# A change to a kernel

A Trainium2 kernel in raw Bass. Each change is traced through the code before it is run; then its result is given, and at the end why.

## The inputs

From the reference program:

~~~python
D_MODEL = 1024
BATCH = 1
SEQ = 1024
DEPTH = 1
HEAD_DIM = 64
NSA_HEADS = 8
NSA_KV_GROUPS = 2
NSA_HPG = NSA_HEADS // NSA_KV_GROUPS
FOX_HEADS = 8
CMP_LEN = 32
CMP_STRIDE = 16
SEL_LEN = 64
N_SEL = 16
WINDOW = 512
Q_BLOCK = 128
N_EXPERT_GROUPS = 4
EXPERTS_PER_GROUP = 8
N_EXPERTS = N_EXPERT_GROUPS * EXPERTS_PER_GROUP
EXPERT_TOP_K = 2
D_EXPERT = D_MODEL // 2
MOE_BLOCK = 128
NORM_EPS = 1e-6
NEG = -1e30
FORCE = 1e9
NSA_W = NSA_HEADS * HEAD_DIM
NSA_KV_W = NSA_KV_GROUPS * HEAD_DIM
FOX_W = FOX_HEADS * HEAD_DIM
IN_SIZES = (NSA_W, 6 * NSA_KV_W, 3 * NSA_HEADS, 3 * FOX_W, FOX_HEADS, 2 * D_MODEL)
D_IN = sum(IN_SIZES)
IN_SPLITS = tuple(int(v) for v in np.cumsum(IN_SIZES)[:-1])
kernel_name = "hybrid_nsa_fox_hmoe_block"
_drawn_inputs = setup_inputs
def setup_inputs(seed: int = 0) -> dict:
    key = jax.random.key(seed)
    ks = jax.random.split(key, 26)
    f32 = jnp.float32
    L = DEPTH
    nrm = lambda k, shape, fan: jax.random.normal(k, shape, f32) * fan ** -0.5
    gain = lambda k: 1.0 + 0.05 * jax.random.normal(k, (L, D_MODEL), f32)
    return {
        "x": jax.random.normal(ks[0], (BATCH, SEQ, D_MODEL), f32),
        "c": jax.random.normal(ks[1], (BATCH, D_MODEL), f32),
        "w_ada": 0.5 * nrm(ks[2], (L, D_MODEL, 6 * D_MODEL), D_MODEL),
        "b_ada": 0.02 * jax.random.normal(ks[3], (L, 6 * D_MODEL), f32),
        "g_pre_mix": gain(ks[4]),
        "g_post_mix": gain(ks[5]),
        "g_pre_ffn": gain(ks[6]),
        "g_post_ffn": gain(ks[7]),
        "w_in": nrm(ks[8], (L, D_MODEL, D_IN), D_MODEL),
        "b_forget": jax.random.uniform(ks[9], (L, FOX_HEADS), f32, 1.0, 6.0),
        "cmp_pe_k": 0.1 * jax.random.normal(ks[10], (L, CMP_LEN, HEAD_DIM), f32),
        "cmp_w1_k": nrm(ks[11], (L, CMP_LEN, HEAD_DIM, HEAD_DIM), CMP_LEN * HEAD_DIM),
        "cmp_w2_k": nrm(ks[12], (L, HEAD_DIM, HEAD_DIM), HEAD_DIM),
        "cmp_pe_v": 0.1 * jax.random.normal(ks[13], (L, CMP_LEN, HEAD_DIM), f32),
        "cmp_w1_v": nrm(ks[14], (L, CMP_LEN, HEAD_DIM, HEAD_DIM), CMP_LEN * HEAD_DIM),
        "cmp_w2_v": nrm(ks[15], (L, HEAD_DIM, HEAD_DIM), HEAD_DIM),
        "w_o_nsa": nrm(ks[16], (L, NSA_W, D_MODEL), NSA_W),
        "w_o_fox": nrm(ks[17], (L, FOX_W, D_MODEL), FOX_W),
        "w_out": nrm(ks[18], (L, D_MODEL, D_MODEL), D_MODEL),
        "w_router_group": nrm(ks[19], (L, D_MODEL, N_EXPERT_GROUPS), D_MODEL),
        "b_router_group": 0.01 * jax.random.normal(ks[20], (L, N_EXPERT_GROUPS), f32),
        "w_router_expert": nrm(ks[21], (L, D_MODEL, N_EXPERTS), D_MODEL),
        "b_router_expert": 0.01 * jax.random.normal(ks[22], (L, N_EXPERTS), f32),
        "w_exp_gate": nrm(ks[23], (L, N_EXPERTS, D_MODEL, D_EXPERT), D_MODEL),
        "w_exp_up": nrm(ks[24], (L, N_EXPERTS, D_MODEL, D_EXPERT), D_MODEL),
        "w_exp_down": nrm(ks[25], (L, N_EXPERTS, D_EXPERT, D_MODEL), D_EXPERT),
    }
def setup_inputs(seed=0):
    import zlib
    import numpy as np
    out = dict(_drawn_inputs(seed))
    spreads = {}
    factors = {'g_post_ffn': 4.124, 'cmp_pe_k': 5.979, 'b_router_group': 3.826, 'b_router_expert': 3.504}
    for name, (base, spread) in spreads.items():
        noise = np.random.default_rng([zlib.crc32(name.encode()), seed]).standard_normal(out[name].shape)
        drawn = base * np.exp(spread * noise) if base else spread * noise
        out[name] = __import__('jax').numpy.asarray(drawn.astype(out[name].dtype))
    for name, factor in factors.items():
        out[name] = (out[name] * factor).astype(out[name].dtype)
    return out
~~~

## The kernel

This version passes the check below. Parts that the changes do not touch are left out, as marked.

~~~python
from contextlib import ExitStack
import concourse.bass as bass
from concourse import mybir
ALU = mybir.AluOpType
ACT = mybir.ActivationFunctionType
AX = mybir.AxisListType
F32 = mybir.dt.float32
F32R = mybir.dt.float32r
I32 = mybir.dt.int32
U32 = mybir.dt.uint32
P = 128
S = 1024
D = 1024
NT = S // P
ND = D // P
HD = 64
NSA_HEADS, NSA_GROUPS, FOX_HEADS = 8, 2, 8
CMP_LEN, CMP_STRIDE = 32, 16
# ... lines 19 to 28 left out
C_GL = 1280
C_QB, C_KB, C_VB = 1304, 1816, 2328
C_F = 2840
C_MG = 2848
N_OVF = 2 * S // (P + 1)
N_COL = N_EXP + N_OVF + 1
Q_SLOTS = 2
class Chain:
    def __init__(self, eng, sem, base=0):
        self.eng, self.sem, self.base, self.n = eng, sem, base, 0
    def link(self, instruction):
        instruction.then_inc(self.sem, 1)
        self.n += 1
        self.eng.wait_ge(self.sem, self.base + self.n)
def allocator(nc, ctx):
    def sb(name, shape, dt=F32, side="left"):
        return ctx.enter_context(nc.sbuf_tensor(name, shape, dt, side=side))
    def ps(name, shape, dt=F32):
        return ctx.enter_context(nc.psum_tensor(name, shape, dt))
    def sem(name):
        return ctx.enter_context(nc.semaphore(name))
    return sb, ps, sem
class Constants:
    def __init__(self, sb):
        self.ident, self.ident_r = sb("ident", [P, P]), sb("ident_r", [P, P], F32R)
        self.ones, self.eps = sb("ones", [P, P]), sb("eps", [P, 1])
        self.csilu = sb("csilu", [P, ND])
def constants(nc, g, d):
    with ExitStack() as ctx:
        sb, ps, sem = allocator(nc, ctx)
# ... lines 59 to 63 left out
        loaded, made, turned, copied, exped, step = (
            sem(n) for n in ("c_loaded", "c_made", "c_turned", "c_copied", "c_exped", "c_step"))
        block = ctx.enter_context(nc.Block())
        @block.sync
        def _(sp):
            sp.dma_start(crow[:, :], d["c"].rearrange("a (k p) -> (a k) p", p=P)).then_inc(loaded, 16)
        @block.gpsimd
        def _(pool):
            pool.memset(g.ident[:, :], 0.0).then_inc(step, 1)
            pool.memset(g.ones[:, :], 1.0).then_inc(step, 1)
            pool.memset(g.eps[:, :], EPS).then_inc(step, 1)
            pool.wait_ge(step, 3)
            pool.affine_select(out=g.ident[:, :], in_=g.ident[:, :], compare_op=ALU.not_equal, fill=1.0,
                               base=0, pattern=[[-1, P]], channel_multiplier=1).then_inc(made, 1)
        @block.tensor
        def _(pe):
            pe.wait_ge(loaded, 16)
            pe.wait_ge(made, 1)
            pe.transpose(cps[:, :], crow[:, :], g.ident[0:ND, 0:ND]).then_inc(turned, 1)
        @block.scalar
        def _(act):
            act.wait_ge(turned, 1)
            act.activation(cexp[:, :], cps[:, :], ACT.Exp, scale=-1.0).then_inc(exped, 1)
        @block.vector
        def _(dve):
            dve.wait_ge(exped, 1)
            chain = Chain(dve, copied)
            chain.link(dve.tensor_copy(ccol[:, :], cps[:, :]))
# ... lines 92 to 133 stand in the diff
                        chain.link(dve.scalar_tensor_tensor(
# ... lines 135 to 202 stand in the diff
                                    tps[s][1][:, :].rearrange("p (k t) -> p k t", t=P)).then_inc(out_d, 1)
        @block.tensor
# ... lines 205 to 210 stand in the diff
                    pe.wait_ge(shifted, i + 1)
                    pe.wait_ge(out_a, i + 1)
                    pe.wait_ge(out_d, i + 1)
                    for k in range(ND):
# ... lines 215 to 226 stand in the diff
        fln = sb("f_ln", [P, NT, FOX_HEADS])
        gexp = sb("gate_exp", [P, NT, NG])
        fT = sb("f_turned", [FOX_HEADS, S])
# ... lines 230 to 245 stand in the diff
        @block.gpsimd
        def _(pool):
            pool.memset(valid[:, :], 1.0).then_inc(made, 1)
            pool.memset(zero[:, :], 0.0).then_inc(made, 1)
            pool.wait_ge(made, 2)
            pool.affine_select(out=valid[:, :], in_=valid[:, :], compare_op=ALU.is_ge, fill=0.0,
                               base=-(CMP_LEN - 1), pattern=[[0, 1]], channel_multiplier=1).then_inc(made, 1)
        @block.tensor
        def _(pe):
            pe.wait_ge(loaded, 48)
            for i in range(NT):
                for k in range(ND):
# ... lines 258 to 263 stand in the diff
            last.then_inc(turned, 1)
        @block.scalar
        def _(act):
            act.wait_ge(multiplied, 1)
            act.activation(gexp[:, :, :], logits[:, :, 0:NG], ACT.Exp, scale=-1.0).then_inc(aexp, 1)
            act.wait_ge(step, 3)
# ... lines 270 to 275 stand in the diff
            dve.wait_ge(aexp, 1)
            chain = Chain(dve, step)
            chain.link(dve.tensor_tensor(f[:, :, :], logits[:, :, NG:],
                                         bf[:, :].unsqueeze(1).to_broadcast([P, NT, FOX_HEADS]), ALU.add))
            chain.link(dve.tensor_scalar(fneg[:, :, :], f[:, :, :], -1.0, None, ALU.mult))
            chain.link(dve.tensor_tensor(fneg[:, :, :], f[:, :, :], fneg[:, :, :], ALU.min))
            chain.link(dve.tensor_scalar_add(gexp[:, :, :], gexp[:, :, :], 1.0))
            chain.link(dve.reciprocal(gates[:, :, :], gexp[:, :, :]))
            dve.wait_ge(aexp, 3)
            chain.link(dve.tensor_scalar(f[:, :, :], f[:, :, :], 0.0, None, ALU.min))
            chain.link(dve.tensor_tensor(fln[:, :, :], f[:, :, :], fln[:, :, :], ALU.subtract))
            dve.wait_ge(made, 3)
            cmp_gates = gates[:, 0, :].rearrange("p (h b) -> p h b", b=3)[:, :, 0]
            chain.link(dve.tensor_scalar(cmp_gates, cmp_gates, valid[:, 0:1], None, ALU.mult))
            dve.wait_ge(turned, 1)
            dve.tensor_tensor_scan(fT[:, 0:512], fps[0][:, :], zero[:, 0:512], 0.0, ALU.add, ALU.add
                                   ).then_inc(turned, 1)
            dve.wait_ge(turned, 2)
            dve.tensor_tensor_scan(fT[:, 512:S], fps[1][:, :], zero[:, 512:S], fT[:, 511:512], ALU.add, ALU.add
                                   ).then_inc(step, 1)
CR_SCORE = 2
CR_TURN = 6
# ... lines 298 to 302 left out
class Unit:
    def __init__(self, h, i, k0, nk, br, first):
        self.h, self.i, self.k0, self.nk, self.br, self.first = h, i, k0, nk, br, first
# ... lines 306 to 310 left out
class AttentionBuffers:
    def __init__(self, nc, ctx, tag):
        sb, ps, sem = allocator(nc, ctx)
        self.tag, self.counts = tag, {}
        self.S = [ps(f"{tag}_S{s}", [P, S]) for s in range(2)]
# ... lines 316 to 327 left out
        self.probs, self.turned = sem(f"{tag}_probs"), sem(f"{tag}_turned")
# ... lines 329 to 333 left out
        self.w_loaded, self.cleared = sem(f"{tag}_w_loaded"), sem(f"{tag}_cleared")
def in_register(eng, a, value):
    if eng.engine not in a.counts:
# ... lines 337 to 339 left out
def attend_pe(pe, g, a, units, t, operands):
    N, C = len(units), n_chunks(units)
    before = [n_chunks(units[:n]) for n in range(N + 1)]
# ... lines 343 to 345 left out
        q, ks, _, mask = operands(u)
# ... lines 347 to 384 left out
    for half in range(2):
# ... lines 386 to 389 left out
def attend_act(act, a, units, t):
    N, C = len(units), n_chunks(units)
    before = [n_chunks(units[:n]) for n in range(N + 1)]
    u0, c0, h0 = t * N, t * (C + Y_CHUNKS), t * C
    def exps(n):
# ... lines 395 to 398 left out
        act.activation(x, x, ACT.Exp, bias=a.low[:, n % 4:n % 4 + 1], scale=-1.0,
                       accum_out=a.rsum[:, n % 4:n % 4 + 1]).then_inc(a.probs, 1)
# ... lines 401 to 414 left out
def attend_dve(dve, a, units, t, bias_of, gated, yT):
    N, C = len(units), n_chunks(units)
    before = [n_chunks(units[:n]) for n in range(N + 1)]
    u0, c0, h0 = t * N, t * (C + Y_CHUNKS), t * C
    def add_bias(n):
# ... lines 420 to 422 left out
        count = in_register(dve, a, c0 + (chunks + CR_TURN))
        dve.wait_ge(a.score_read, CR_SCORE)
        dve.wait_ge(a.turned, count)
        dve.tensor_tensor_reduce(out=a.X[n % 2][:, 0:u.nk], in0=a.S[n % 2][:, 0:u.nk], in1=bias_of(u),
                                 scale=1.0, scalar=3e38, op0=ALU.add, op1=ALU.min,
                                 accum_out=a.low[:, n % 4:n % 4 + 1]).then_inc(a.score_read, 1)
# ... lines 429 to 474 left out
    for half in range(2):
# ... lines 476 to 478 left out
def attend_pool(pool, a, units, t, gate_of):
    N = len(units)
    u0 = t * N
    def guard(n):
        c = slice(n % 4, n % 4 + 1)
        count = in_register(pool, a, u0 + n + 1)
# ... lines 485 to 498 left out
    for half in range(2):
# ... lines 500 to 509 left out
LOW, HIGH = slice(0, HD), slice(HD, P)
# ... lines 511 to 514 left out
    for h, part in enumerate((LOW, HIGH)):
        last = dve.scalar_tensor_tensor(out=q[h][HIGH, :], in0=ps[part, :], scalar=NEG_SCALE,
                                        in1=q[h][LOW, :].bitcast(F32), op0=ALU.mult, op1=ALU.subtract)
    return last
def keys_act(act, ps, k_hi):
    for h, part in enumerate((LOW, HIGH)):
        act.activation(k_hi[h][LOW, :], ps[part, :], ACT.Copy)
        last = act.activation(k_hi[h][HIGH, :], ps[part, :], ACT.Copy)
    return last
def keys_dve(dve, ps, k_hi, k_lo):
    for h, part in enumerate((LOW, HIGH)):
        dve.tensor_tensor(k_lo[h][LOW, :], ps[part, :], k_hi[h][LOW, :].bitcast(F32), ALU.subtract)
        last = dve.tensor_tensor(k_lo[h][HIGH, :], ps[part, :], k_hi[h][LOW, :].bitcast(F32), ALU.subtract)
# ... lines 528 to 533 left out
def fox(nc, g, d, hT, yT, fsum_dram, y_dram):
    units = [Unit(h=h, i=i, k0=0, nk=(i + 1) * P, br=0, first=True) for h in range(2) for i in range(NT)]
    N = len(units)
    PAIRS = FOX_HEADS // 2
    with ExitStack() as ctx:
        sb, ps, sem = allocator(nc, ctx)
# ... lines 540 to 550 left out
        block = ctx.enter_context(nc.Block())
        @block.sync
        def _(sp):
# ... lines 554 to 563 left out
            for j in range(N_COL - N_EXP):
                sp.dma_start(y_dram[(N_EXP + j) * P:(N_EXP + j + 1) * P, :], zero[:, :]).then_inc(blanked, 16)
# ... lines 566 to 570 left out
        def _(pe):
            pe.wait_ge(masked, 4)
            with pe.Fori(0, PAIRS) as t:
                pe.wait_ge(a.score_read, t * N + CR_SCORE)
                pe.wait_ge(a.w_loaded, t * 48 + 48)
                project_columns(pe, a, 0, wq, hT)
                project_columns(pe, a, 1, wk, hT)
                pe.wait_ge(a.proj_d, t * 3 + 2)
                project_rows(pe, a, 0, wv, hT)
                pe.wait_ge(a.proj_d, t * 3 + 4)
                attend_pe(pe, g, a, units, t, operands)
        @block.scalar
        def _(act):
            with act.Fori(0, PAIRS) as t:
                act.wait_ge(a.proj_done, t * 3 + 1)
                queries_act(act, a.S[0], q).then_inc(a.proj_a, 1)
                act.wait_ge(a.proj_done, t * 3 + 2)
                keys_act(act, a.S[1], k_hi).then_inc(a.proj_a, 1)
                act.wait_ge(a.proj_done, t * 3 + 3)
                values_act(act, a.S[0], v).then_inc(a.proj_a, 1)
                attend_act(act, a, units, t)
        @block.gpsimd
        def _(pool):
            pool.sem_inc(a.sum_used, CR_FAC)
            pool.memset(mask_f[:, :], 0.0).then_inc(masked, 1)
            pool.memset(zero[:, :], 0.0).then_inc(blank, 1)
            pool.wait_ge(masked, 1)
            pool.affine_select(out=mask_f[:, :], in_=mask_f[:, :], compare_op=ALU.is_ge, fill=2.0 ** 99, base=0,
                               pattern=[[-1, P]], channel_multiplier=1).then_inc(masked, 1)
            with pool.Fori(0, PAIRS) as t:
                attend_pool(pool, a, units, t, None)
        @block.vector
        def _(dve):
# ... lines 604 to 607 left out
            dve.sem_inc(a.turned, CR_TURN)
# ... lines 609 to 611 left out
            dve.tensor_copy(mask[:, :], mask_f[:, :]).then_inc(masked, 1)
            dve.tensor_copy(g.ident_r[:, :], g.ident[:, :]).then_inc(masked, 1)
            with dve.Fori(0, PAIRS) as t:
                dve.wait_ge(a.proj_a, t * 3 + 1)
                queries_dve(dve, a.S[0], q).then_inc(a.proj_d, 1)
                dve.wait_ge(a.proj_a, t * 3 + 2)
                keys_dve(dve, a.S[1], k_hi, k_lo).then_inc(a.proj_d, 1)
                dve.wait_ge(a.proj_a, t * 3 + 3)
# ... lines 620 to 663 stand in the diff
        for i in range(NT):
            k0 = max(0, i * P - WINDOW)
            units += [Unit(h=h, i=i, br=CMP, k0=0, nk=HD, first=True),
                      Unit(h=h, i=i, br=SEL, k0=0, nk=(i + 1) * P, first=False),
                      Unit(h=h, i=i, br=WIN, k0=k0, nk=(i + 1) * P - k0, first=False)]
    N = len(units)
    W_CMP = NT * HD
    W_WIN = WINDOW + P
    X_SEL, X_WIN, X_CMP = 0, S, S + W_WIN
    W_TAB = S + W_WIN + W_CMP
    PPG = NSA_HEADS // NSA_GROUPS // 2
    G_TILES = 3 + PPG
# ... lines 676 to 685 stand in the diff
        k_hi = [sb(f"nsa_kh{b}", [P, S], F32R) for b in range(2)]
        k_lo = [sb(f"nsa_kl{b}", [P, S], F32R) for b in range(2)]
        v = sb("nsa_v", [P, NT * 2, P], F32R)
        kvc = sb("nsa_kvc", [P, S])
        hid = sb("cmp_hid", [P, N_CMP])
        cube = sb("cmp_cube", [P, N_CMP])
        act_out = sb("cmp_exp", [P, N_CMP])
        hidT = sb("cmp_hidT", [P, HD])
# ... lines 694 to 696 left out
        dist = room[:, 0:W_TAB]
        bias = room[:, W_TAB:3 * W_TAB].rearrange("p (h n) -> p h n", h=2)
        pair_gates = sb("pair_gates", [P, NT, 6])
        w_group, cmp_pe, cmp_act, cmp_dve, tables, made = (
            sem(n) for n in ("nsa_w_group", "cmp_pe", "cmp_act", "cmp_dve", "tables", "dist_made"))
        C_DVE, C_ACT, C_PE = 9, 4, 2
        block = ctx.enter_context(nc.Block())
        @block.sync
        def _(sp):
            with sp.Fori(0, NSA_GROUPS) as grp:
                sp.wait_ge(a.proj_d, grp * G_TILES + 1)
                for w, half, c in ((wc, LOW, C_KCMP), (wc, HIGH, C_VCMP), (wk, LOW, C_KSLC), (wk, HIGH, C_KWIN),
                                   (wv, LOW, C_VSLC), (wv, HIGH, C_VWIN)):
                    sp.dma_start(w[:, :, half], d["w_in"][0, :, bass.ds(grp * HD + c, HD)].rearrange("(k p) n -> p k n", p=P)
                                 ).then_inc(w_group, 16)
                with sp.Fori(0, PPG) as pr:
                    t = grp * PPG + pr
                    sp.wait_ge(a.proj_d, grp * G_TILES + pr * 4 + 1)
                    sp.dma_start(wq[:, :, :], d["w_in"][0, :, bass.ds(t * P + C_QA, P)].rearrange("(k p) n -> p k n", p=P)
                                 ).then_inc(a.w_loaded, 16)
        def operands(u):
            tile = slice(u.i * P, (u.i + 1) * P)
# ... lines 719 to 732 left out
        def _(pe):
            with pe.Fori(0, NSA_GROUPS) as grp:
# ... lines 735 to 748 left out
                pe.matmul(a.O[1][0:HD, HD:P], hidT[:, :], w2[:, HIGH], start=True, stop=True).then_inc(cmp_pe, 1)
# ... lines 750 to 759 left out
        def _(act):
            with act.Fori(0, NSA_GROUPS) as grp:
                act.wait_ge(a.proj_done, grp * G_TILES + 1)
                act.activation(kvc[:, 0:512], a.S[0][:, 0:512], ACT.Copy).then_inc(a.proj_a, 1)
# ... lines 764 to 768 left out
                act.activation(act_out[:, :], cube[:, :], ACT.Exp, scale=-GELU_B).then_inc(cmp_act, 1)
# ... lines 770 to 779 left out
        def _(pool):
# ... lines 781 to 798 left out
            with pool.Fori(0, NSA_GROUPS) as grp:
                with pool.Fori(0, PPG) as pr:
                    t = grp * PPG + pr
                    count = in_register(pool, a, t * N + CR_SCORE)
# ... lines 803 to 808 left out
                    count = in_register(pool, a, t * 4 + 3)
# ... lines 810 to 854 left out
def merge(nc, g, d, hT, yaT, ybT, mixT, mod, w_out, w_out_loaded):
    NY = yaT.shape[1]
    W_ADA, CREDIT = 256, 2 * ND
    with ExitStack() as ctx:
        sb, ps, sem = allocator(nc, ctx)
# ... lines 860 to 863 left out
        w_ada = [sb(f"mg_wada{h}", [P, ND, W_ADA]) for h in range(2)]
        bank = [[ps(f"mg_ps{h}{m}", [P, 512]) for m in range(4)] for h in range(2)]
        loaded = [sem(f"mg_loaded{s}") for s in range(2)]
        ada_loaded = [sem(f"mg_ada_loaded{h}") for h in range(2)]
        weighed = sem("mg_weighed")
        multiplied, exped, plus1, step, used, mixed = (
            sem(n) for n in ("mg_multiplied", "mg_exped", "mg_plus1", "mg_step", "mg_used", "mg_mixed"))
        block = ctx.enter_context(nc.Block())
# ... lines 872 to 910 left out
        def _(act):
            with act.Fori(0, ND) as c:
                for h in range(2):
                    n = c * 2 + h
                    act.wait_ge(multiplied, n + 5)
                    act.wait_ge(used, n + 1)
                    act.activation(e[h][:, 0, :], bank[h][0][:, :], ACT.Exp, scale=-1.0)
                    act.activation(e[h][:, 1, :], bank[h][1][:, :], ACT.Exp, scale=-1.0).then_inc(exped, 1)
        @block.vector
        def _(dve):
            dve.sem_inc(used, 2)
            dve.sem_inc(weighed, CREDIT)
            with dve.Fori(0, ND) as c:
                for h in range(2):
# ... lines 925 to 933 left out
                    part = mod[:, bass.ds(n * W_ADA, W_ADA)]
# ... lines 935 to 940 left out
        def _(pool):
            pool.sem_inc(mixed, 2)
            with pool.Fori(0, ND) as c:
                for h in range(2):
                    pool.wait_ge(used, c * 2 + h + 3)
                    pool.tensor_tensor(mixT[:, bass.ds(c, 1), halves[h]], prod[h][:, 0, :].unsqueeze(1),
                                       prod[h][:, 1, :].unsqueeze(1), ALU.add).then_inc(mixed, 1)
def project_out(nc, g, d, mixT, mod, w, w_out_loaded, x1, logits, h2_dram, expert_weights):
    GT_M, SH_F, SC_F, GT_F = (slice(i * D, (i + 1) * D) for i in range(4))
    NL = N_GRP + N_EXP
    with ExitStack() as ctx:
        sb, ps, sem = allocator(nc, ctx)
        b_ada = sb("b_ada_sb", [P, 4 * D])
        wr = sb("w_router", [P, ND, NL])
        br = sb("b_router", [P, NL])
        gain = sb("gains", [P, D])
        mt = [sb(f"mt{s}", [P, ND, P]) for s in range(2)]
        x = [sb(f"xo{s}", [P, D]) for s in range(2)]
        scaled = [sb(f"scaled{s}", [P, D]) for s in range(2)]
        h2 = [sb(f"h2{s}", [P, D]) for s in range(2)]
        h2T = sb("h2T", [P, ND, P])
        ms = [sb(f"oms{s}", [P, 2]) for s in range(2)]
        rstd = [sb(f"orstd{s}", [P, 2]) for s in range(2)]
        junk = b_ada[:, 0:D]
# ... lines 965 to 968 left out
        b_loaded, summed, added = (sem(f"o_{n}") for n in ("b_loaded", "summed", "added"))
        x_loaded = [sem(f"o_x_loaded{s}") for s in range(2)]
        stored = [sem(f"o_stored{s}") for s in range(2)]
        w_loaded, gains, gain_used, staged, mixed, astep, dstep, shifted, turned, out_a, out_d, routed, logit = (
# ... lines 973 to 975 left out
        block = ctx.enter_context(nc.Block())
# ... lines 977 to 986 left out
        def _(sp):
# ... lines 988 to 996 left out
            def load(i, s):
                sp.wait_ge(dstep, i * D_STEPS + 3)
                sp.dma_start(x[s][:, :], d["x"][0, bass.ds(i * P, P), :]).then_inc(x_loaded[s], 16)
# ... lines 1000 to 1039 left out
        def _(act):
# ... lines 1041 to 1043 left out
            def norms(i, s):
# ... lines 1045 to 1050 left out
                chain.link(act.activation(junk[:, :], x1[:, bass.ds(i, 1), :].rearrange("p a n -> p (a n)"), ACT.Square,
                                          scale=D ** -0.5, accum_out=ms[s][:, 1:2]))
# ... lines 1053 to 1060 left out
        def _(pool):
            with pool.Fori(0, NT // 2) as r:
                for s in range(2):
                    i = r * 2 + s
                    pool.wait_ge(dstep, i * D_STEPS + (CREDIT + 5))
                    pool.tensor_tensor(h2[s][:, :], h2[s][:, :], mod[:, SH_F], ALU.add).then_inc(shifted, 1)
        @block.vector
        def _(dve):
# ... lines 1069 to 1075 left out
            with dve.Fori(0, 4 * D // 512) as n:
                part = mod[:, bass.ds(n * 512, 512)]
# ... lines 1078 to 1108 left out
def route(nc, g, logits, rows, weights, ids, overflow):
    with ExitStack() as ctx:
        sb, ps, sem = allocator(nc, ctx)
# ... lines 1112 to 1131 left out
        both = sb("both", [P, NT, E])
        before = sb("before_me", [P, P])
# ... lines 1134 to 1153 left out
        R = ps("rank_ps", [P, NT * E])
        C = ps("count_ps", [P, E])
        ID = ps("ids_ps", [P, N_COL])
        made, step, ranked, aexp = (sem(f"r_{n}") for n in ("made", "step", "ranked", "aexp"))
        counted = {}
        block = ctx.enter_context(nc.Block())
# ... lines 1160 to 1257 left out
        def _(act):
            act.wait_ge(step, counted["gsub"])
            act.activation(gsub[:, :, :], gsub[:, :, :], ACT.Exp).then_inc(aexp, 1)
            act.wait_ge(step, counted["diff"])
            act.activation(diff[:, :], diff[:, :], ACT.Exp).then_inc(aexp, 1)
        @block.tensor
        def _(pe):
            pe.wait_ge(step, counted["prefix"])
            pe.wait_ge(made, 11)
            pe.matmul(R[:, :], before[:, :], both[:, :, :].rearrange("p t e -> p (t e)"), start=True, stop=False)
            pe.matmul(R[:, :], g.ones[:, :], prefix[:, 0:NT, :].rearrange("p t e -> p (t e)"), start=False, stop=True)
            pe.matmul(C[:, :], g.ones[:, :], prefix[:, NT, :], start=True, stop=True).then_inc(ranked, 1)
            pe.wait_ge(step, counted["slots"])
            for n in range(T2):
                last = pe.matmul(ID[:, :], at_slot[:, n, :], at_block[:, n, :], start=(n == 0), stop=(n == T2 - 1))
            last.then_inc(ranked, 1)
# ... lines 1274 to 1289 left out
class ExpertWeights:
    def __init__(self, sb, sem, room):
        KD = D_EXP // P
        self.gate, self.up = [], []
        self.add_slot(sb)
        self.down = [room[:, s * KD * D:(s + 1) * KD * D].rearrange("p (k n) -> p k n", n=D) for s in range(2)]
        self.gu_loaded = [sem(f"e_gu_loaded{s}") for s in range(2)]
        self.d_loaded = [sem(f"e_d_loaded{s}") for s in range(2)]
# ... lines 1298 to 1307 left out
def experts(nc, g, d, w, ids, overflow, h2_dram, y_dram):
    KD = D_EXP // P
    with ExitStack() as ctx:
        sb, ps, sem = allocator(nc, ctx)
# ... lines 1312 to 1326 left out
        x_loaded = [sem(f"e_x_loaded{s}") for s in range(2)]
        y_stored = [sem(f"e_y_stored{s}") for s in range(2)]
        (copied, x_turned, x_out_a, x_out_d, gate_done, gu_done, exped, step, a_turned, a_out, down_done, y_out) = (
            sem(f"e_{n}") for n in ("copied", "x_turned", "x_out_a", "x_out_d", "gate_done", "gu_done", "exped",
                                    "step", "a_turned", "a_out", "down_done", "y_out"))
        block = ctx.enter_context(nc.Block())
# ... lines 1333 to 1360 left out
        def _(pool):
            count = pool.alloc_register("e_count")
# ... lines 1363 to 1527 left out
def combine(nc, g, d, rows, weights, x1, mod, y_dram, out):
    GT_F = slice(3 * D, 4 * D)
    with ExitStack() as ctx:
        sb, ps, sem = allocator(nc, ctx)
# ... lines 1532 to 1534 left out
        total = [sb(f"c_sum{s}", [P, D]) for s in range(2)]
        ms = [sb(f"c_ms{s}", [P, 1]) for s in range(2)]
        rstd = [sb(f"c_rstd{s}", [P, 1]) for s in range(2)]
        junk = sb("c_junk", [P, D])
        loaded = [sem(f"c_loaded{s}") for s in range(2)]
        stored = [sem(f"c_stored{s}") for s in range(2)]
        copied, step, astep, weighed = (sem(f"c_{n}") for n in ("copied", "step", "astep", "weighed"))
        D_STEPS, CREDIT = 5, 10
        block = ctx.enter_context(nc.Block())
        @block.gpsimd
        def _(pool):
            count = pool.alloc_register("c_count")
            with pool.Fori(0, NT // 2) as r:
                for s in range(2):
                    i = r * 2 + s
                    pool.reg_mov(count, i * D_STEPS + 2)
                    pool.wait_ge(step, count)
                    pool.tensor_copy(wk[s][:, :], weights[:, :, bass.ds(i, 1)].rearrange("p k a -> p (k a)")
                                     ).then_inc(weighed, 1)
                    for k in range(2):
                        pool.tensor_copy(idx[s][k][:, :], rows[:, k, bass.ds(i, 1)]).then_inc(copied, 1)
                    pool.reg_mov(count, i * 2 + 2)
                    for k in range(2):
                        pool.wait_ge(step, CREDIT)
                        pool.wait_ge(copied, count)
                        pool.indirect_dma_start(out=yk[s][k][:, :], out_offset=None, in_=y_dram,
                                                in_offset=bass.IndirectOffsetOnAxis(ap=idx[s][k][:, :], axis=0)
                                                ).then_inc(loaded[s], 16)
        @block.vector
        def _(dve):
            dve.sem_inc(step, CREDIT)
            with dve.Fori(0, NT // 2) as r:
                for s in range(2):
                    i = r * 2 + s
                    chain = Chain(dve, step, i * D_STEPS + CREDIT)
                    dve.wait_ge(loaded[s], r * 32 + 32)
                    dve.wait_ge(weighed, i + 1)
                    dve.wait_ge(stored[s], r * 16 + 16)
# ... lines 1573 to 1579 left out
                    chain.link(dve.tensor_tensor(total[s][:, :], total[s][:, :],
                                                 x1[:, bass.ds(i, 1), :].rearrange("p a n -> p (a n)"), ALU.add))
        @block.scalar
        def _(act):
            with act.Fori(0, NT // 2) as r:
                for s in range(2):
                    i = r * 2 + s
                    chain = Chain(act, astep, i * 2)
                    act.wait_ge(step, i * D_STEPS + (CREDIT + 2))
                    chain.link(act.activation(junk[:, :], total[s][:, :], ACT.Square, scale=D ** -0.5, accum_out=ms[s][:, :]))
                    chain.link(act.activation(ms[s][:, :], ms[s][:, :], ACT.Sqrt, bias=g.eps[:, :]))
        @block.sync
        def _(sp):
            for s in range(2):
                sp.sem_inc(stored[s], 16)
            with sp.Fori(0, NT // 2) as r:
                for s in range(2):
                    i = r * 2 + s
                    sp.wait_ge(step, i * D_STEPS + (CREDIT + 5))
                    sp.dma_start(out[0, bass.ds(i * P, P), :], total[s][:, :]).then_inc(stored[s], 16)
            for s in range(2):
                sp.wait_ge(stored[s], (NT // 2 + 1) * 16)
def decoder_block(nc, d, out):
    fsum_dram = nc.dram_tensor("fsum", [FOX_HEADS, S], F32).ap()
    h2_dram = nc.dram_tensor("h2_rows", [S, D], F32).ap()
    y_dram = nc.dram_tensor("expert_rows", [N_COL * P, D], F32).ap()
    with ExitStack() as ctx:
        sb, _, sem = allocator(nc, ctx)
        g = Constants(sb)
        room = sb("room", [P, ND * S])
        mixT = room[:, :].rearrange("p (k t) -> p k t", t=S)
        constants(nc, g, d)
        with ExitStack() as mixers:
            msb, _, _ = allocator(nc, mixers)
            hT = msb("hT", [P, ND, S])
# ... lines 1615 to 1626 stand in the diff
            w_out_loaded = sem("w_out_loaded")
            merge(nc, g, d, hT, yaT, ybT, mixT, mod, w_out, w_out_loaded)
        x1 = sb("x1", [P, NT, D])
        expert_weights = ExpertWeights(sb, sem, room)
        logits = sb("logits", [P, NT, N_GRP + N_EXP])
        rows, weights = sb("rows", [P, 2, NT], U32), sb("weights", [P, 2, NT])
        ids = sb("ids", [P, N_COL], U32)
        overflow = sb("overflow", [P, 2 + N_OVF], I32)
        project_out(nc, g, d, mixT, mod, w_out, w_out_loaded, x1, logits, h2_dram, expert_weights)
        late.close()
        route(nc, g, logits, rows, weights, ids, overflow)
        experts(nc, g, d, expert_weights, ids, overflow, h2_dram, y_dram)
        combine(nc, g, d, rows, weights, x1, mod, y_dram, out)
_INS = ['x', 'c', 'w_ada', 'b_ada', 'g_pre_mix', 'g_post_mix', 'g_pre_ffn', 'g_post_ffn', 'w_in', 'b_forget',
        'cmp_pe_k', 'cmp_w1_k', 'cmp_w2_k', 'cmp_pe_v', 'cmp_w1_v', 'cmp_w2_v', 'w_o_nsa', 'w_o_fox', 'w_out',
# ... lines 1642 to 1659 left out
~~~

## The check

Each version is built for the chip and then run in the instruction-level simulator with its race detector on. The run must end, and the outputs must be finite and agree with the reference within bounds. A version can fail by a data race, a semaphore race, a deadlock, NaN or inf, wrong values, a read of memory that it has not written, or a refusal by the build. The simulator fills memory that was never written with NaN and refuses most reads of bytes that still belong to an earlier tile.

## Change 1, to the kernel above

~~~diff
--- before.py
+++ after.py
@@ -92,42 +92,106 @@
             chain.link(dve.tensor_scalar_add(cden[:, :], cexp[:, :], 1.0))
             chain.link(dve.reciprocal(cexp[:, :], cden[:, :]))
             dve.tensor_tensor(g.csilu[:, :], ccol[:, :], cexp[:, :], ALU.mult).then_inc(copied, 1)
-def modulation(nc, g, d, first, count, out):
+class Early:
+    def __init__(self, sb, sem):
+        self.w_small = sb("w_small", [P, ND, 3 * NSA_HEADS + FOX_HEADS], side="right")
+        self.b_forget = sb("b_forget_all", [P, FOX_HEADS], side="right")
+        self.w1 = sb("cmp_w1", [P, CMP_LEN, P], side="right")
+        self.w2 = sb("cmp_w2", [P, P], side="right")
+        self.pe_rows = sb("pe_rows", [CMP_LEN, P], side="right")
+        self.pec = sb("cmp_pec", [P, 1], side="right")
+        self.small_loaded, self.cmp_loaded, self.cleared = sem("small_loaded"), sem("cmp_loaded"), sem("cmp_cleared")
+    def load(self, eng, d):
+        NG = 3 * NSA_HEADS
+        for part, c, n in ((slice(0, NG), C_GL, NG), (slice(NG, NG + FOX_HEADS), C_F, FOX_HEADS)):
+            eng.dma_start(self.w_small[:, :, part], d["w_in"][0, :, c:c + n].rearrange("(k p) n -> p k n", p=P)
+                          ).then_inc(self.small_loaded, 16)
+        eng.dma_start(self.b_forget[:, :], d["b_forget"][0:1, :].to_broadcast([P, FOX_HEADS])
+                      ).then_inc(self.small_loaded, 16)
+        for part, x, y, z in ((LOW, d["cmp_w1_k"], d["cmp_w2_k"], d["cmp_pe_k"]),
+                              (HIGH, d["cmp_w1_v"], d["cmp_w2_v"], d["cmp_pe_v"])):
+            eng.dma_start(self.w1[part, :, part], x[0].rearrange("l d e -> d l e")).then_inc(self.cmp_loaded, 16)
+            eng.dma_start(self.w2[part, part], y[0]).then_inc(self.cmp_loaded, 16)
+            eng.dma_start(self.pe_rows[:, part], z[0]).then_inc(self.cmp_loaded, 16)
+    def clear(self, pool):
+        for w in (self.w1[LOW, :, HIGH], self.w1[HIGH, :, LOW], self.w2[LOW, HIGH], self.w2[HIGH, LOW]):
+            pool.memset(w, 0.0).then_inc(self.cleared, 1)
+def normalise_input(nc, g, d, hT, early, room):
     W = 512
+    CHUNKS = 2 * D // W
     with ExitStack() as ctx:
         sb, ps, sem = allocator(nc, ctx)
-        wada = [sb(f"wada{s}_{first}", [P, ND, W]) for s in range(2)]
-        bias = [sb(f"bada{s}_{first}", [P, W]) for s in range(2)]
-        part = [sb(f"mpart{s}_{first}", [P, W]) for s in range(2)]
-        total = [ps(f"mtotal{s}_{first}", [P, W]) for s in range(2)]
-        loaded = [sem(f"m_loaded{s}_{first}") for s in range(2)]
-        step, summed, free = (sem(f"{n}_{first}") for n in ("m_step", "m_summed", "m_free"))
+        wada = [sb(f"wada{s}", [P, ND, W]) for s in range(2)]
+        bias = sb("bada", [P, 2 * D])
+        part = [sb(f"mpart{s}", [P, W]) for s in range(2)]
+        mod = sb("mod_mix", [P, 2 * D])
+        gain = sb("gain_pre", [P, D])
+        scale = sb("scale_mix", [P, D])
+        x = room[:, :].rearrange("p (t n) -> p t n", n=D)
+        h = [sb(f"ht{s}", [P, D]) for s in range(2)]
+        junk = sb("junk", [P, D])
+        ms = sb("ms", [P, NT])
+        rstd = sb("rstd", [P, NT])
+        rstd_i = [sb(f"rstd_i{s}", [P, 1]) for s in range(2)]
+        total = [ps(f"mtotal{s}", [P, W]) for s in range(2)]
+        tps = [[ps(f"tps{s}{b}", [P, 512]) for b in range(2)] for s in range(2)]
+        loaded = [sem(f"m_loaded{s}") for s in range(2)]
+        x_loaded = [sem(f"n_x_loaded{s}") for s in range(2)]
+        step, summed, free = (sem(n) for n in ("m_step", "m_summed", "m_free"))
+        vectors, squared, rooted, pstep, scaled, shifted, turned, out_a, out_d = (
+            sem(n) for n in ("n_vectors", "n_squared", "n_rooted", "n_pstep", "n_scaled", "n_shifted",
+                             "n_turned", "n_out_a", "n_out_d"))
         STEPS = ND + 1
         block = ctx.enter_context(nc.Block())
         @block.sync
         def _(sp):
-            with sp.Fori(0, count // 2) as r:
+            with sp.Fori(0, CHUNKS // 2) as r:
                 for s in range(2):
                     n = r * 2 + s
                     sp.wait_ge(free, n + 1)
-                    sp.dma_start(wada[s][:, :, :], d["w_ada"][0, :, bass.ds(n * W + first * W, W)]
+                    sp.dma_start(wada[s][:, :, :], d["w_ada"][0, :, bass.ds(n * W, W)]
                                  .rearrange("(k p) n -> p k n", p=P)).then_inc(loaded[s], 16)
-                    sp.dma_start(bias[s][:, :], d["b_ada"][0:1, bass.ds(n * W + first * W, W)]
-                                 .to_broadcast([P, W])).then_inc(loaded[s], 16)
-        @block.tensor
-        def _(pe):
-            with pe.Fori(0, count // 2) as r:
-                for s in range(2):
-                    n = r * 2 + s
-                    pe.wait_ge(step, n * STEPS + ND)
-                    pe.matmul(total[s][:, :], g.ones[:, :], part[s][:, :], start=True, stop=True).then_inc(summed, 1)
+            early.load(sp, d)
+        @block.scalar
+        def _(act):
+            for half in range(2):
+                t = slice(half * NT // 2, (half + 1) * NT // 2)
+                act.dma_start(x[:, t, :], d["x"][0].rearrange("(t p) n -> p t n", p=P)[:, t, :]
+                              ).then_inc(x_loaded[half], 16)
+            act.dma_start(bias[:, :], d["b_ada"][0:1, 0:2 * D].to_broadcast([P, 2 * D])).then_inc(vectors, 16)
+            act.dma_start(gain[:, :], d["g_pre_mix"][0:1, :].to_broadcast([P, D])).then_inc(vectors, 16)
+            act.sem_inc(squared, 1)
+            for half in range(2):
+                act.wait_ge(x_loaded[half], 16)
+                with act.Fori(0, NT // 2) as t:
+                    i = t + half * NT // 2
+                    act.wait_ge(squared, i + 1)
+                    act.activation(junk[:, :], x[:, bass.ds(i, 1), :].rearrange("p a n -> p (a n)"), ACT.Square,
+                                   scale=D ** -0.5, accum_out=ms[:, bass.ds(i, 1)]).then_inc(squared, 1)
+            act.wait_ge(squared, NT + 1)
+            act.activation(ms[:, :], ms[:, :], ACT.Sqrt, bias=g.eps[:, :]).then_inc(rooted, 1)
+            with act.Fori(0, NT // 2) as r:
+                for s in range(2):
+                    i = r * 2 + s
+                    act.wait_ge(turned, i + 1)
+                    act.activation(hT[:, 0:4, bass.ds(i * P, P)],
+                                   tps[s][0][:, :].rearrange("p (k t) -> p k t", t=P), ACT.Copy).then_inc(out_a, 1)
+        @block.gpsimd
+        def _(pool):
+            early.clear(pool)
+            with pool.Fori(0, NT // 2) as r:
+                for s in range(2):
+                    i = r * 2 + s
+                    pool.wait_ge(scaled, i + 3)
+                    pool.tensor_tensor(h[s][:, :], h[s][:, :], mod[:, 0:D], ALU.add).then_inc(shifted, 1)
         @block.vector
         def _(dve):
             dve.sem_inc(free, 2)
-            with dve.Fori(0, count // 2) as r:
+            dve.wait_ge(vectors, 32)
+            with dve.Fori(0, CHUNKS // 2) as r:
                 for s in range(2):
                     n = r * 2 + s
-                    dve.wait_ge(loaded[s], r * 32 + 32)
+                    dve.wait_ge(loaded[s], r * 16 + 16)
                     chain = Chain(dve, step, n * STEPS)
                     chain.link(dve.tensor_scalar(part[s][:, :], wada[s][:, 0, :], g.csilu[:, 0:1], None, ALU.mult))
                     for k in range(1, ND):
@@ -135,68 +199,23 @@
                             out=part[s][:, :], in0=wada[s][:, k, :], scalar=g.csilu[:, k:k + 1],
                             in1=part[s][:, :], op0=ALU.mult, op1=ALU.add))
                     dve.wait_ge(summed, n + 1)
-                    chain.link(dve.tensor_tensor(out[:, bass.ds(n * W, W)], total[s][:, :], bias[s][:, :], ALU.add))
+                    chain.link(dve.tensor_tensor(mod[:, bass.ds(n * W, W)], total[s][:, :],
+                                                 bias[:, bass.ds(n * W, W)], ALU.add))
                     dve.sem_inc(free, 1)
-def normalise_input(nc, g, d, mod, hT):
-    with ExitStack() as ctx:
-        sb, ps, sem = allocator(nc, ctx)
-        gain = sb("gain_pre", [P, D])
-        scale = sb("scale_mix", [P, D])
-        x = [sb(f"xt{s}", [P, D]) for s in range(2)]
-        h = [sb(f"ht{s}", [P, D]) for s in range(2)]
-        junk = sb("junk", [P, D])
-        ms = [sb(f"ms{s}", [P, 1]) for s in range(2)]
-        rstd = [sb(f"rstd{s}", [P, 1]) for s in range(2)]
-        tps = [[ps(f"tps{s}{b}", [P, 512]) for b in range(2)] for s in range(2)]
-        loaded = [sem(f"n_loaded{s}") for s in range(2)]
-        gained, squared, pstep, scaled, shifted, turned, out_a, out_d = (
-            sem(n) for n in ("n_gained", "n_squared", "n_pstep", "n_scaled", "n_shifted",
-                             "n_turned", "n_out_a", "n_out_d"))
-        block = ctx.enter_context(nc.Block())
-        @block.sync
-        def _(sp):
-            sp.dma_start(gain[:, :], d["g_pre_mix"][0:1, :].to_broadcast([P, D])).then_inc(gained, 16)
-            with sp.Fori(0, NT // 2) as r:
-                for s in range(2):
-                    i = r * 2 + s
-                    sp.wait_ge(scaled, i + 1)
-                    sp.dma_start(x[s][:, :], d["x"][0, bass.ds(i * P, P), :]).then_inc(loaded[s], 16)
-        @block.scalar
-        def _(act):
-            with act.Fori(0, NT // 2) as r:
-                for s in range(2):
-                    i = r * 2 + s
-                    act.wait_ge(loaded[s], r * 16 + 16)
-                    act.wait_ge(scaled, i + 1)
-                    act.activation(junk[:, :], x[s][:, :], ACT.Square, scale=D ** -0.5,
-                                   accum_out=ms[s][:, :]).then_inc(squared, 1)
-                    act.wait_ge(squared, i * 2 + 1)
-                    act.activation(ms[s][:, :], ms[s][:, :], ACT.Sqrt, bias=g.eps[:, :]).then_inc(squared, 1)
-                    act.wait_ge(turned, i + 1)
-                    act.activation(hT[:, 0:4, bass.ds(i * P, P)],
-                                   tps[s][0][:, :].rearrange("p (k t) -> p k t", t=P), ACT.Copy).then_inc(out_a, 1)
-        @block.gpsimd
-        def _(pool):
-            with pool.Fori(0, NT // 2) as r:
-                for s in range(2):
-                    i = r * 2 + s
-                    pool.wait_ge(scaled, i + 3)
-                    pool.tensor_tensor(h[s][:, :], h[s][:, :], mod[:, 0:D], ALU.add).then_inc(shifted, 1)
-        @block.vector
-        def _(dve):
-            dve.wait_ge(gained, 16)
             dve.scalar_tensor_tensor(out=scale[:, :], in0=mod[:, D:2 * D], scalar=1.0, in1=gain[:, :],
                                      op0=ALU.add, op1=ALU.mult).then_inc(scaled, 1)
-            dve.wait_ge(scaled, 1)
-            dve.sem_inc(scaled, 1)
+            dve.wait_ge(rooted, 1)
+            dve.reciprocal(rstd[:, :], ms[:, :]).then_inc(scaled, 1)
+            dve.wait_ge(scaled, 2)
             with dve.Fori(0, NT // 2) as r:
                 for s in range(2):
                     i = r * 2 + s
-                    dve.wait_ge(squared, i * 2 + 2)
-                    dve.reciprocal(rstd[s][:, :], ms[s][:, :]).then_inc(pstep, 1)
+                    dve.wait_ge(scaled, i + 1)
+                    dve.tensor_copy(rstd_i[s][:, :], rstd[:, bass.ds(i, 1)]).then_inc(pstep, 1)
                     dve.wait_ge(pstep, i + 1)
                     dve.wait_ge(out_d, i + 1)
-                    dve.scalar_tensor_tensor(out=h[s][:, :], in0=x[s][:, :], scalar=rstd[s][:, :], in1=scale[:, :],
+                    dve.scalar_tensor_tensor(out=h[s][:, :], in0=x[:, bass.ds(i, 1), :].rearrange("p a n -> p (a n)"),
+                                             scalar=rstd_i[s][:, :], in1=scale[:, :],
                                              op0=ALU.mult, op1=ALU.mult).then_inc(scaled, 1)
                     dve.wait_ge(turned, i + 1)
                     dve.tensor_copy(hT[:, 4:8, bass.ds(i * P, P)],
@@ -205,6 +224,11 @@
         def _(pe):
             pe.sem_inc(out_d, 2)
             pe.sem_inc(out_a, 2)
+            with pe.Fori(0, CHUNKS // 2) as r:
+                for s in range(2):
+                    n = r * 2 + s
+                    pe.wait_ge(step, n * STEPS + ND)
+                    pe.matmul(total[s][:, :], g.ones[:, :], part[s][:, :], start=True, stop=True).then_inc(summed, 1)
             with pe.Fori(0, NT // 2) as r:
                 for s in range(2):
                     i = r * 2 + s
@@ -215,12 +239,14 @@
                         last = pe.transpose(tps[s][k // 4][:, (k % 4) * P:(k % 4 + 1) * P],
                                             h[s][:, k * P:(k + 1) * P], g.ident[:, :])
                     last.then_inc(turned, 1)
-def gates_and_forget(nc, g, d, hT, gates, fsum_dram):
+def gates_and_forget(nc, g, hT, early, gates, fsum_dram):
     NG = 3 * NSA_HEADS
     with ExitStack() as ctx:
         sb, ps, sem = allocator(nc, ctx)
-        w = sb("w_small", [P, ND, NG + FOX_HEADS])
-        bf = sb("b_forget_all", [P, FOX_HEADS])
+        w, bf, loaded = early.w_small, early.b_forget, early.small_loaded
+        pe_cols = sb("pe_cols", [P, CMP_LEN])
+        pe_ps = ps("pe_ps", [P, CMP_LEN])
+        pec_ps = ps("pec_ps", [P, 1])
         zero = sb("zero_f", [FOX_HEADS, S])
         f = sb("f_logit", [P, NT, FOX_HEADS])
         fneg = sb("f_neg", [P, NT, FOX_HEADS])
@@ -230,16 +256,11 @@
         valid = sb("cmp_valid", [P, 1])
         logits = ps("small_logits", [P, NT, NG + FOX_HEADS])
         fps = [ps(f"fps{b}", [FOX_HEADS, 512]) for b in range(2)]
-        loaded, made, multiplied, aexp, step, turned, stored = (
-            sem(n) for n in ("g_loaded", "g_made", "g_multiplied", "g_exp", "g_step", "g_turned", "g_stored"))
+        cmp_step, made, multiplied, aexp, step, turned, stored = (
+            sem(n) for n in ("g_cmp_step", "g_made", "g_multiplied", "g_exp", "g_step", "g_turned", "g_stored"))
         block = ctx.enter_context(nc.Block())
         @block.sync
         def _(sp):
-            sp.dma_start(w[:, :, 0:NG], d["w_in"][0, :, C_GL:C_GL + NG].rearrange("(k p) n -> p k n", p=P)
-                         ).then_inc(loaded, 16)
-            sp.dma_start(w[:, :, NG:], d["w_in"][0, :, C_F:C_F + FOX_HEADS].rearrange("(k p) n -> p k n", p=P)
-                         ).then_inc(loaded, 16)
-            sp.dma_start(bf[:, :], d["b_forget"][0:1, :].to_broadcast([P, FOX_HEADS])).then_inc(loaded, 16)
             sp.wait_ge(step, 9)
             sp.dma_start(fsum_dram, fT[:, :]).then_inc(stored, 16)
             sp.wait_ge(stored, 16)
@@ -258,6 +279,13 @@
                     last = pe.matmul(logits[:, i, :], hT[:, k, i * P:(i + 1) * P], w[:, k, :],
                                      start=(k == 0), stop=(k == ND - 1))
             last.then_inc(multiplied, 1)
+            pe.wait_ge(early.cmp_loaded, 96)
+            pe.wait_ge(early.cleared, 4)
+            pe.transpose(pe_ps[:, :], early.pe_rows[:, :], g.ident[0:CMP_LEN, 0:CMP_LEN]).then_inc(cmp_step, 1)
+            pe.wait_ge(cmp_step, 2)
+            for l in range(CMP_LEN):
+                last = pe.matmul(pec_ps[:, :], early.w1[:, l, :], pe_cols[:, l:l + 1], start=(l == 0), stop=(l == CMP_LEN - 1))
+            last.then_inc(cmp_step, 1)
             pe.wait_ge(step, 7)
             for i in range(NT):
                 last = pe.transpose(fps[i // 4][:, (i % 4) * P:(i % 4 + 1) * P], fln[:, i, :], g.ident[:, :])
@@ -270,6 +298,10 @@
             act.activation(fln[:, :, :], fneg[:, :, :], ACT.Exp).then_inc(aexp, 1)
             act.wait_ge(aexp, 2)
             act.activation(fln[:, :, :], fln[:, :, :], ACT.Ln, bias=1.0).then_inc(aexp, 1)
+            act.wait_ge(cmp_step, 1)
+            act.activation(pe_cols[:, :], pe_ps[:, :], ACT.Copy).then_inc(cmp_step, 1)
+            act.wait_ge(cmp_step, 3)
+            act.activation(early.pec[:, :], pec_ps[:, :], ACT.Copy).then_inc(cmp_step, 1)
         @block.vector
         def _(dve):
             dve.wait_ge(loaded, 48)
@@ -620,44 +652,7 @@
                 values_dve(dve, a.S[0], v).then_inc(a.proj_d, 1)
                 dve.wait_ge(decayed, t * 32 + 32)
                 attend_dve(dve, a, units, t, lambda u: decay[:, u.h, 0:u.nk], False, yT)
-def compression_constants(nc, g, d, w1, w2, pec):
-    with ExitStack() as ctx:
-        sb, ps, sem = allocator(nc, ctx)
-        pe_rows = sb("pe_rows", [CMP_LEN, P])
-        pe_cols = sb("pe_cols", [P, CMP_LEN])
-        pe_ps = ps("pe_ps", [P, CMP_LEN])
-        pec_ps = ps("pec_ps", [P, 1])
-        cleared, loaded, multiplied, copied = (
-            sem(n) for n in ("k_cleared", "k_loaded", "k_multiplied", "k_copied"))
-        block = ctx.enter_context(nc.Block())
-        @block.gpsimd
-        def _(pool):
-            pool.memset(w1[LOW, :, HIGH], 0.0).then_inc(cleared, 1)
-            pool.memset(w1[HIGH, :, LOW], 0.0).then_inc(cleared, 1)
-            pool.memset(w2[LOW, HIGH], 0.0).then_inc(cleared, 1)
-            pool.memset(w2[HIGH, LOW], 0.0).then_inc(cleared, 1)
-        @block.sync
-        def _(sp):
-            for part, x, y, z in ((LOW, d["cmp_w1_k"], d["cmp_w2_k"], d["cmp_pe_k"]), (HIGH, d["cmp_w1_v"], d["cmp_w2_v"], d["cmp_pe_v"])):
-                sp.dma_start(w1[part, :, part], x[0].rearrange("l d e -> d l e")).then_inc(loaded, 16)
-                sp.dma_start(w2[part, part], y[0]).then_inc(loaded, 16)
-                sp.dma_start(pe_rows[:, part], z[0]).then_inc(loaded, 16)
-        @block.tensor
-        def _(pe):
-            pe.wait_ge(loaded, 96)
-            pe.wait_ge(cleared, 4)
-            pe.transpose(pe_ps[:, :], pe_rows[:, :], g.ident[0:CMP_LEN, 0:CMP_LEN]).then_inc(multiplied, 1)
-            pe.wait_ge(copied, 1)
-            for l in range(CMP_LEN):
-                last = pe.matmul(pec_ps[:, :], w1[:, l, :], pe_cols[:, l:l + 1], start=(l == 0), stop=(l == CMP_LEN - 1))
-            last.then_inc(multiplied, 1)
-        @block.vector
-        def _(dve):
-            dve.wait_ge(multiplied, 1)
-            dve.tensor_copy(pe_cols[:, :], pe_ps[:, :]).then_inc(copied, 1)
-            dve.wait_ge(multiplied, 2)
-            dve.tensor_copy(pec[:, :], pec_ps[:, :]).then_inc(copied, 1)
-def nsa(nc, g, d, hT, yT, gates, room):
+def nsa(nc, g, d, early, hT, yT, gates, room):
     CMP, SEL, WIN = range(3)
     units = []
     for h in range(2):
@@ -676,10 +671,7 @@
     GELU_A, GELU_B = 0.044715, 2 * (2 / 3.141592653589793) ** 0.5
     with ExitStack() as ctx:
         sb, ps, sem = allocator(nc, ctx)
-        w1 = sb("cmp_w1", [P, CMP_LEN, P])
-        w2 = sb("cmp_w2", [P, P])
-        pec = sb("cmp_pec", [P, 1])
-        compression_constants(nc, g, d, w1, w2, pec)
+        w1, w2, pec = early.w1, early.w2, early.pec
         a = AttentionBuffers(nc, ctx, "nsa")
         wq, wk, wv, wc = (sb(f"nsa_w{n}", [P, ND, P]) for n in "qkvc")
         q = [sb(f"nsa_q{h}", [P, S], F32R) for h in range(2)]
@@ -1615,12 +1607,11 @@
             yaT, ybT = msb("yaT", [P, NSA_HEADS * HD // P, S]), msb("ybT", [P, FOX_HEADS * HD // P, S])
             gates = msb("gates", [P, NT, 3 * NSA_HEADS])
             with ExitStack() as first:
-                mod = allocator(nc, first)[0]("mod_mix", [P, 2 * D])
-                modulation(nc, g, d, 0, 4, mod)
-                normalise_input(nc, g, d, mod, hT)
-            gates_and_forget(nc, g, d, hT, gates, fsum_dram)
-            fox(nc, g, d, hT, ybT, fsum_dram, y_dram)
-            nsa(nc, g, d, hT, yaT, gates, room)
+                early = Early(allocator(nc, first)[0], sem)
+                normalise_input(nc, g, d, hT, early, room)
+                gates_and_forget(nc, g, hT, early, gates, fsum_dram)
+                fox(nc, g, d, hT, ybT, fsum_dram, y_dram)
+                nsa(nc, g, d, early, hT, yaT, gates, room)
             mod = sb("mod_ffn", [P, 4 * D], side="right")
             late = ctx.enter_context(ExitStack())
             w_out = allocator(nc, late)[0]("w_out_sb", [P, ND, D], side="right")
~~~

### Trace

1. Hunks in order.
- H1: adds `Early` (six right-side SBUF tensors; `small_loaded`, `cmp_loaded`, `cleared`). It merges `modulation` into `normalise_input`. `x` becomes a view of `room`, loaded by ScalarE DMAs. `ms` and `rstd` become [P, NT], with `accum_out=ms[:, bass.ds(i, 1)]`. `bias` is loaded once on `vectors`, and `loaded[s]` counts 16 per trip. `squared` gets a credit; `rooted` is new.
- H2: the VectorE stream writes `mod` from a `bias` slice, does one `reciprocal`, copies into `rstd_i[s]` per tile, and changes the `scaled` counts.
- H3: the modulation matmuls into `total[s]` move to the front of the TensorE stream.
- H4, H5: `gates_and_forget` takes `w`, `bf`, `loaded` from `early`, adds `pe_cols`, `pe_ps`, `pec_ps` and `cmp_step`, and drops three DMAs.
- H6, H7: a TensorE transpose, 32 matmuls and two ScalarE copies on `cmp_step`.
- H8, H9: `compression_constants` is removed; `nsa` uses `early.w1/w2/pec`.
- H10: `early` lives through four phases.

2. PSUM banks. `normalise_input` has 2 `total` and 4 `tps` tensors of 2 KiB, which is 6 banks. `gates_and_forget` has `pe_ps` (128 B), `pec_ps` (4 B), `logits` (8×32×4 = 1 KiB) and 2 `fps`, at most 5 banks. Both fit in 8. How small PSUM tensors are placed is not printed.

3. SBUF in `normalise_input`, KiB per partition. Persistent: constants about 1.6, `room` 32, `hT` 32, `yaT` 16, `ybT` 16, `gates` 0.75, together 98.3. `Early`: 1 + 16 + 0.5 + 0.5 plus small items, about 18.1. Local: `wada` 32, `bias` 8, `part` 4, `mod` 8, `gain` 4, `scale` 4, `h` 8, `junk` 4, together 72. The total is about 188.5, under roughly 208. `fox` gains 18.1 KiB, but its buffers are left out, so that total cannot be formed. `nsa` already held `w1`, `w2` and `pec` and gains about 1.6.

4. Modulation loop, CHUNKS = 4. The `bias` DMA no longer increments `loaded[s]`, so `r * 16 + 16` gives 16 then 32 per slot, which matches one DMA per trip. SP at n=2 waits `free >= 3`: the credit of 2 plus the increment after n=0, which follows a chain wait. TensorE waits `step >= 8, 17, 26, 35`. The rewrite of `total[0]` at n=2 needs step 26, past the read at step 9. `dve.wait_ge(vectors, 32)` is the full count of two DMAs and covers `bias` and `gain`. Counts agree.

5. Squares on ScalarE. After the credit `squared` is 1. i=0 waits 1 and leaves 2; i=4 first waits `x_loaded[1] >= 16`, then 5; i=7 waits 8 and leaves 9. The `Sqrt` waits NT+1 = 9. Each `junk` rewrite is ordered by that chain, and all eight `ms` columns are written before the root. `x` is 8×1024 fp32, exactly `room`. Is a register-held offset on `accum_out` legal? The old code used a static `ms[s][:, :]`, and the change itself copies `rstd` into a static `rstd_i[s]` for the pointer scalar. The Trainium skill does not say. This remains an open build risk, not a finding.

6. `scaled`. The `scale` write makes 1, the reciprocal (after `rooted >= 1`) makes 2, and `wait_ge(scaled, 2)` covers both. The `h` write of tile i makes i+3, which matches Pool's `i + 3`. Can the `scale` write read `mod` early? The last chain link waits for step 36, so it cannot. Pool's read of `mod[:, 0:D]` follows `scaled >= 3`.

7. `rstd_i[s]` reuse. The copy at i overwrites what the tile i−2 `scalar_tensor_tensor` read. That op leaves `scaled` = i+1, and the line is `dve.wait_ge(scaled, i + 1)`. At i=2 it waits 3 (tile 0), at i=7 it waits 8 (tile 5). `pstep >= i + 1` orders the copy before its use. VectorE reads `x` after `rooted`, which follows both `x_loaded` waits on ScalarE. Ordered throughout.

8. `h[s]` and `tps[s]`. `out_d >= i + 1` with credit 2 means the copy of tile i−2 is complete, and that copy followed `turned >= i − 1`. The waits are unchanged. ScalarE's removed `scaled` wait guarded the old `ms[s]` slots, which no longer exist. The `hT` copy keeps `turned >= i + 1`. A cycle? The ScalarE squares depend only on DMAs. TensorE does 4 matmuls then transposes, and VectorE does the modulation then the tiles, in the same order. No engine waits backwards.

9. `early.load` is not awaited in the first block. It writes right-side tensors that stay allocated. `pe.wait_ge(loaded, 48)` and `dve.wait_ge(loaded, 48)` equal the three DMAs, and `cmp_loaded >= 96` equals six. The semaphores come from the outer `sem` and survive the block. The Pool memsets write the off-diagonal blocks while the DMAs write the diagonal blocks, which are disjoint bytes. `cleared >= 4` precedes the `w1` read. `LOW` and `HIGH` are module names resolved at call time.

10. `cmp_step`. Transpose 1, ScalarE copy 2, last matmul 3, ScalarE copy 4; each increment follows a wait on the one before. A deadlock? ScalarE reaches the copy after `step >= 3` and `aexp` = 3. VectorE passes `aexp >= 3` and reaches step 7 without TensorE. TensorE finishes the 32 matmuls and then waits for `step >= 7`. The chain completes. Nothing waits for 4, so the read of `pec` two blocks later rests on the block boundary, whose code is not printed. The removed block also ended on an unwaited copy into `pec`.

11. Bank overlap in `gates_and_forget`. The TensorE transpose into `pe_ps` follows the `multiplied` increment with no wait on the `logits` readers, so it can run while ScalarE and VectorE read `logits`. The Trainium skill (PSUM — Partial Sum Buffer) states that two engines on one bank and quadrant collide even at different addresses. The three tensors total 1156 B, so they collide only if the allocator packs them into one bank. The allocator's rule is not printed, so no fault follows from the printed lines.

12. `room`. `nsa` rewrites it blocks later; the `x` DMAs were awaited and every read is followed by a wait. Values: `Square` with scale D^-0.5, `Sqrt` with `eps`, the reciprocal and the `pec` sum are the same arithmetic as before. `w2` is covered by the same 96 and 4.

13. Weighing. No fault is certain on the printed lines. The possible ones, by when they would be met, are a build refusal of the dynamic `accum_out` or of space in `fox`, then a shared bank for `pe_ps` and `logits`. The riskiest new access that the code itself orders is the `rstd_i[s]` overwrite, closed by `dve.wait_ge(scaled, i + 1)`. The forecast is a pass, with a build refusal as the main alternative.

Verdict before the run: it passes the check (chance of passing: 60 in 100).

### Result

The version failed with a data race.

~~~text
RaceCondition: Serialization hazard (Pool instruction with Q7 core 0 writing SBUF partitions 64-79 then Pool instruction with Q7 core 4 writing SBUF partitions 64-79): the earlier instruction is Pool instruction #13 and engine Pool is only synchronized with Pool instructions through #9 when the current instruction issues; two Q7 cores both reading, or both writing, the same 16 SBUF partitions at the same time can corrupt data and hang the Pool engine (seen on trn2 hardware). Make the Pool engine wait for the earlier instruction's completion before it issues the current one.
Earlier instruction:
I-223 :  PL Memset out=[dt.float32@cmp_w2_set+8192:[[128, 64], [1, 64]]] mode=Const constant=0  update:S[cmp_cleared]++1
Current instruction:
I-234 :  PL TensorTensor wait:S[n_scaled]>=R[Pool_tmp_231] out=[dt.float32@ht0_set:[[1024, 128], [1, 1024]]] in=[dt.float32@ht0_set:[[1024, 128], [1, 1024]], dt.float32@mod_mix_set:[[2048, 128], [1, 1024]]] op=AluOpType.add  update:S[n_shifted]++1
~~~

## Trying a fix

The earlier instruction, Pool instruction #13, is the last memset of `early.clear(pool)`: `w2[HIGH, LOW]` starts at partition 64, so Q7 core 0 writes partitions 64-79. The current one is the first `pool.tensor_tensor` on `h[0]`, all 128 partitions from 0, where core 4 writes 64-79. Its only wait is `scaled >= 3`, which no memset increments; Pool is synchronized only through #9. Core 4 may therefore begin while core 0 still writes. The change set this off with its `early.clear(pool)` line before the loop. The `w1[HIGH, :, LOW]` memset has the same partition shift. A repair must make Pool wait for all four completions before the loop; `cleared` counts them. Waiting at the end of `clear` covers both HIGH memsets and any caller.

~~~diff
--- before.py
+++ after.py
@@ -117,4 +117,5 @@
         for w in (self.w1[LOW, :, HIGH], self.w1[HIGH, :, LOW], self.w2[LOW, HIGH], self.w2[HIGH, LOW]):
             pool.memset(w, 0.0).then_inc(self.cleared, 1)
+        pool.wait_ge(self.cleared, 4)
 def normalise_input(nc, g, d, hT, early, room):
     W = 512
~~~

Four memsets raise `cleared` to exactly 4, and nothing else raises it, so Pool's wait ends and orders both HIGH memsets before the first add on `h[0]`. The memsets wait on no engine, so no cycle forms; TensorE's later wait for 4 keeps its meaning. No space is added. A second fault could still show past this point, chiefly `pe_ps` sharing a PSUM bank with `logits`, whose placement is not printed. A pass is likelier. Chance of passing: 82 in 100.

The patched version passed the check.

The pass confirms that the missing wait was the only fault the check found, and clears the other risks the forecast named as far as the simulator goes; the patched version was not run on a chip. The patch cures the fault: Pool waits for real completions. It gives up only an overlap of the memsets with the first add. Only the two HIGH memsets need the wait, not all four as the try says: the LOW ones start at partition 0, as the add does, so the same cores serve the same partitions. The count of 4 is simply the one that includes the last memset. A wait between `early.clear(pool)` and the `Fori` would serve as well.

## Why change 1 failed

The deciding rule is that two Q7 cores must not both read, or both write, the same 16 partitions at once, even in different tensors; it comes from the message. The Trainium skill (GPSIMD Engine Reference) adds that consecutive Pool instructions are no barrier between cores. In the passing kernel the four memsets were the whole Pool stream of `compression_constants`, so only the block's end followed them. In the changed kernel the add waits behind the modulation loop, but nothing on that path waits for the memsets, so no wait keeps them apart.

The trace in hindsight. Step 9 stopped short at a sentence that is true as far as it goes: "The Pool memsets write the off-diagonal blocks while the DMAs write the diagonal blocks, which are disjoint bytes." It compared the memsets with the DMAs and the TensorE reader, and not with the next write in the Pool stream. No other step made that comparison. Step 6 looked at the wait on `scaled` for `h` and `mod` alone, and `cleared` was awaited only by TensorE in the following block.

That omission left step 13's "No fault is certain on the printed lines" false, its list of possible faults incomplete and its forecast of a pass wrong. The bank, space and semaphore counts of steps 2 to 8, 10 and 11 recount correctly, up to rounding in step 3 (the gain in `nsa` is nearer 1.5 KiB). The dynamic `accum_out`, the space in `fox` and the placement of `pe_ps` stand unchanged in the patched version, which passed the simulator.

To carry over. When Pool compute instructions are moved into another Pool stream, check them against the earlier and later ones there: where different start partitions make two cores both read, or both write, the same 16 partitions, look for a wait that holds Pool until the earlier instruction has completed, even when the tensors differ.
